# A change to a kernel

A Trainium2 kernel in Tile. Each change is traced through the code before it is run; then its result is given, and at the end why.

## The inputs

From the reference program:

~~~python
D_MODEL = 1024
BATCH = 1
SEQ = 1024
DEPTH = 1
HGRN_WIDTH = D_MODEL
HGRN_HEADS = 8
HGRN_EXPAND = HGRN_WIDTH // HGRN_HEADS
HGRN_HEAD_V = HGRN_WIDTH // HGRN_HEADS
HGRN_FDIM = HGRN_HEADS * HGRN_EXPAND
GLA_HEADS = 4
GLA_KEY = D_MODEL // 2
GLA_VAL = D_MODEL
GLA_HEAD_K = GLA_KEY // GLA_HEADS
GLA_HEAD_V = GLA_VAL // GLA_HEADS
GLA_GATE_RANK = 16
GLA_GATE_TAU = 16.0
N_BRANCH = 2
CHUNK = 64
EPS = 1e-6
F_FLOOR = 1e-20
IN_SPLITS = (HGRN_FDIM, HGRN_FDIM, HGRN_WIDTH, HGRN_WIDTH,
             GLA_KEY, GLA_KEY, GLA_VAL, GLA_VAL,
             GLA_GATE_RANK,
             N_BRANCH * D_MODEL)
D_IN = sum(IN_SPLITS)
IN_OFFSETS = tuple(int(v) for v in np.cumsum(IN_SPLITS)[:-1])
kernel_name = "hybrid_hgrn2_gla_adaln"
_drawn_inputs = setup_inputs
def setup_inputs(seed: int = 0) -> dict:
    key = jax.random.key(seed)
    ks = jax.random.split(key, 16)
    f32 = jnp.float32
    nrm = lambda k, shape, s: jax.random.normal(k, shape, f32) * s
    return {
        "x": nrm(ks[0], (BATCH, SEQ, D_MODEL), 1.0),
        "c": nrm(ks[1], (BATCH, D_MODEL), 1.0),
        "ada_w": nrm(ks[2], (DEPTH, D_MODEL, 3 * D_MODEL), 0.5 * D_MODEL ** -0.5),
        "ada_b": nrm(ks[3], (DEPTH, 3 * D_MODEL), 0.01),
        "norm_w": 1.0 + nrm(ks[4], (DEPTH, D_MODEL), 0.02),
        "w_in": nrm(ks[5], (DEPTH, D_MODEL, D_IN), D_MODEL ** -0.5),
        "hgrn_lb_logits": nrm(ks[6], (DEPTH, HGRN_FDIM), 0.5),
        "hgrn_norm_w": 1.0 + nrm(ks[7], (DEPTH, HGRN_WIDTH), 0.02),
        "gla_alpha_w": nrm(ks[8], (DEPTH, GLA_GATE_RANK, GLA_KEY), GLA_GATE_RANK ** -0.5),
        "gla_alpha_b": nrm(ks[9], (DEPTH, GLA_KEY), 0.1),
        "gla_norm_w": 1.0 + nrm(ks[10], (DEPTH, GLA_HEAD_V), 0.02),
        "w_branch": nrm(ks[11], (DEPTH, N_BRANCH, HGRN_WIDTH, D_MODEL), HGRN_WIDTH ** -0.5),
        "w_out": nrm(ks[12], (DEPTH, D_MODEL, D_MODEL), D_MODEL ** -0.5),
        "final_norm_w": 1.0 + nrm(ks[13], (D_MODEL,), 0.02),
    }
def setup_inputs(seed=0):
    import zlib
    import numpy as np
    out = dict(_drawn_inputs(seed))
    spreads = {}
    factors = {'ada_b': 8.0,
     'norm_w': 8.0,
     'hgrn_norm_w': 8.0,
     'gla_alpha_b': 8.0,
     'gla_norm_w': 8.0,
     'final_norm_w': 2.741}
    for name, (base, spread) in spreads.items():
        noise = np.random.default_rng([zlib.crc32(name.encode()), seed]).standard_normal(out[name].shape)
        drawn = base * np.exp(spread * noise) if base else spread * noise
        out[name] = __import__('jax').numpy.asarray(drawn.astype(out[name].dtype))
    for name, factor in factors.items():
        out[name] = (out[name] * factor).astype(out[name].dtype)
    return out
~~~

## The kernel

This version passes the check below. Parts that the changes do not touch are left out, as marked.

~~~python
from collections import deque
from contextlib import ExitStack
import concourse.bass as bass
import concourse.tile as tile
from concourse import mybir
from concourse.masks import make_identity
from concourse._compat import with_exitstack
# ... lines 8 to 13 stand in the diff
D = 1024
T = 1024
KT = D // P
NCH = T // P
EPS = 1e-6
F_FLOOR = 1e-20
TAU = 16.0
# ... lines 21 to 26 stand in the diff
        self.free_list = deque(range(n))
        self.owner = {}
        self.serial = 0
        self.low = n
    def get(self, shape, dtype=F32):
        if not self.free_list:
            self.dump()
        i = self.free_list.popleft()
        self.low = min(self.low, len(self.free_list))
        self.serial += 1
        t = self.pool.tile([P] + list(shape), dtype, tag=f"s{i}", name=f"b{self.serial}")
        import sys; self.owner[id(t)] = (i, t, f'{sys._getframe(1).f_code.co_name}:{sys._getframe(1).f_lineno}')
        return t
    def dump(self):
        import traceback, collections
        print(collections.Counter(w for _,_,w in self.owner.values()))
    def free(self, *tiles):
        for t in tiles:
            i, _, _ = self.owner.pop(id(t))
            self.free_list.append(i)
@with_exitstack
def hybrid_trunk_kernel(
    ctx: ExitStack,
    tc: tile.TileContext,
    x, c, ada_w, ada_b, norm_w, w_in, lb_logits, hgrn_norm_w,
    alpha_w, alpha_b, gla_norm_w, w_branch, w_out, final_norm_w,
    out,
):
    nc = tc.nc
    x2, o2 = x[0], out[0]
    w_in2 = w_in[0]
    cp = ctx.enter_context(tc.tile_pool(name="const", bufs=1))
    sp = ctx.enter_context(tc.tile_pool(name="slots", bufs=1))
    dp = ctx.enter_context(tc.tile_pool(name="dram", bufs=1, space=bass.MemoryType.DRAM))
    ps_d = ctx.enter_context(tc.tile_pool(name="ps_d", bufs=2, space=bass.MemoryType.PSUM))
    ps_s = ctx.enter_context(tc.tile_pool(name="ps_s", bufs=1, space=bass.MemoryType.PSUM))
    ps_m = ctx.enter_context(tc.tile_pool(name="ps_m", bufs=2, space=bass.MemoryType.PSUM))
    S = Slots(sp, N_SLOTS)
    cnt = [0]
    def dtile():
        cnt[0] += 1
        return ps_d.tile([P, T], F32, tag="d", name=f"pd{cnt[0]}")
    def mtile():
# ... lines 70 to 75 stand in the diff
    nc.gpsimd.memset(ones, 1.0)
# ... lines 77 to 106 stand in the diff
    ssx = cp.tile([P, NCH], F32, name="ssx")
    rsx = cp.tile([P, NCH], F32, name="rsx")
    modv = cp.tile([P, 2, KT], F32, name="modv")
    amul = cp.tile([P, KT], F32, name="amul")
    def split(src, hi=None, lo=None):
        if hi is None:
            hi = S.get(list(src.shape[1:]), F32R)
            lo = S.get(list(src.shape[1:]), F32R)
# ... lines 115 to 146 stand in the diff
        parts = []
        for kk in range(KT // kq):
            b = S.get([kq, 2, nd * P])
            for half in range(2):
                c0 = half * D + d0 * P
                nc.sync.dma_start(b[:, :, half, :], ada_w[0, kk * kq * P:(kk + 1) * kq * P, c0:c0 + nd * P].rearrange(
                    "(k p) f -> p k f", p=P))
            parts.append(b)
# ... lines 155 to 167 stand in the diff
                o = pm[:, half * nd + i:half * nd + i + 1]
                for k in range(on_pe):
# ... lines 170 to 180 stand in the diff
    wb_hi = [S.get([4, 256], F32R) for _ in range(2)]
    wb_lo = [S.get([4, 256], F32R) for _ in range(2)]
    def wg(part, k, f):
        wa, wb = ((wa_hi, wb_hi), (wa_lo, wb_lo))[part]
        if f < 4:
# ... lines 186 to 198 stand in the diff
    def qk_out(f, half, ps):
        dst = qk_t[f][:, half * 512:half * 512 + 512]
        if f < 4:
            nc.scalar.activation(dst, ps, AF.Copy, scale=P ** -0.5)
        else:
            nc.vector.tensor_copy(dst, ps)
    def make_ga(half):
        pg = mtile()
        nc.vector.memset(pg, 0.0)
        for r in range(2):
            for j in range(4):
                d = r * 4 + j
                nc.tensor.matmul(pg[32 * j:32 * j + 16, :], wga[:, d, :], hT[half, d // 2][:, d % 2, :],
                                 start=(r == 0), stop=(r == 1))
        nc.scalar.copy(ga4[:, half * 512:half * 512 + 512], pg)
# ... lines 214 to 245 stand in the diff
        nc.gpsimd.dma_start(aw4[32 * j:32 * j + 16, :], alpha_w[0])
    make_ga(0)
# ... lines 248 to 258 stand in the diff
                pd = dtile()
            ps = pd[:, (f % 2) * 512:(f % 2) * 512 + 512]
            for d in range(KT):
# ... lines 262 to 268 stand in the diff
    oml = cp.tile([P, 8], F32, name="oml")
# ... lines 270 to 275 stand in the diff
        nc.scalar.activation(lb, lb, AF.Exp)
        nc.vector.tensor_copy(lsm, lb)
        nc.vector.reciprocal(lsm, lsm)
        nc.vector.tensor_mul(lb, lb, lsm)
        nc.vector.tensor_sub(lb, lb, lb)
        nc.vector.tensor_scalar(lb, lb, 0.0, 1.0, ALU.max, ALU.min)
        nc.vector.tensor_scalar(oml, lb, -1.0, 1.0, ALU.mult, ALU.add)
    eye32 = cp.tile([P, 32], F32, name="eye32")
    nc.gpsimd.tensor_add(eye32, ident[:, 0:32], ident[:, 32:64])
    nc.gpsimd.tensor_add(eye32, eye32, ident[:, 64:96])
    nc.gpsimd.tensor_add(eye32, eye32, ident[:, 96:128])
# ... lines 287 to 293 left out
    for n in (1, 4):
        m = cp.tile([P, 8 // n, 6, n], F32, name=f"mask{n}")
# ... lines 296 to 300 left out
        masks[n] = m.bitcast(I32)
    m = cp.tile([P, 1, 16], F32, name="mask16")
    nc.gpsimd.memset(m, 1.0)
    band(m[0:32], 16, 32, 1, 0)
# ... lines 305 to 314 stand in the diff
        raw = S.get([KT, P])
        nc.sync.dma_start(raw[:, :, 0:w], src.rearrange("(k p) f -> p k f", p=P))
        return raw, w
    def split_feat(lw):
        raw, w = lw
        hi = S.get([KT, P], F32R)
        lo = S.get([KT, P], F32R)
        split(raw[:, :, 0:w], hi[:, :, 0:w], lo[:, :, 0:w])
        S.free(raw)
        return hi, lo
    def mm_feat(wt, rhs, ps, w=P):
        hi, lo = wt
        r_hi, r_lo = rhs
        for k in range(KT):
            n = 0
            for a, b in ((hi, r_hi), (hi, r_lo), (lo, r_hi)):
                for th in range(2):
                    nc.tensor.matmul(ps[0:w, th * 512:(th + 1) * 512], a[:, k, 0:w],
                                     b[k][:, th * 512:(th + 1) * 512],
                                     start=(k == 0 and n == 0), stop=(k == KT - 1 and n == 2))
                n += 1
            yield
    class Feat:
        raws, parts = 1, 2
        def __init__(self, src, rhs, done, w=P):
            self.src, self.rhs, self.done, self.w = src, rhs, done, w
        def load(self):
            self.lw = load_feat(self.src, self.w)
        def prep(self):
            self.wt = split_feat(self.lw)
        def run(self):
            ps = dtile()
            yield from mm_feat(self.wt, self.rhs(), ps, self.w)
            S.free(*self.wt)
            self.done(ps)
    class Vblk:
        raws, parts = 2, 4
        def __init__(self, col, done):
            self.col, self.done = col, done
        def load(self):
            self.raw = []
            for kk in range(2):
                b = S.get([4, 256])
                nc.sync.dma_start(b, w_in2[kk * 512:(kk + 1) * 512, self.col:self.col + 256].rearrange(
                    "(k p) f -> p k f", p=P))
                self.raw.append(b)
        def prep(self):
            self.wt = []
            for b in self.raw:
                hi = S.get([4, 256], F32R)
                lo = S.get([4, 256], F32R)
                split(b, hi, lo)
                self.wt.append((hi, lo))
                S.free(b)
        def run(self):
            v = [S.get([4, 256]) for _ in range(2)]
            for g in range(2):
                ps = dtile()
                for i in range(4):
                    t = g * 4 + i
                    for k in range(KT):
                        hi, lo = self.wt[k // 4]
                        lh, ll = h_hi[k][:, t * P:(t + 1) * P], h_lo[k][:, t * P:(t + 1) * P]
                        o = ps[:, i * 256:(i + 1) * 256]
                        nc.tensor.matmul(o, lh, hi[:, k % 4, :], start=(k == 0), stop=False)
                        nc.tensor.matmul(o, lh, lo[:, k % 4, :], start=False, stop=False)
                        nc.tensor.matmul(o, ll, hi[:, k % 4, :], start=False, stop=(k == KT - 1))
                        if k % 4 == 3:
                            yield
                nc.scalar.copy(v[g].rearrange("p a b -> p (a b)"), ps)
            for hi, lo in self.wt:
                S.free(hi, lo)
            self.done(v)
    rhs_h = lambda: (h_hi, h_lo)
    def attention(q, k, f, v, vo, V, post):
        nvh = V // P
# ... lines 391 to 449 left out
        for c0 in range(0, 1):
            for g in range(2):
                pg = px[:, g:16:2]
# ... lines 453 to 463 left out
        for n in (16, 32, 64):
# ... lines 465 to 486 left out
            nxt = tot[:, off:off + nb]
# ... lines 488 to 490 left out
            if n == 16:
                cpr(blk[:, :, 16:32], bc(masks[16], [NCH, 16]),
                    sc_ps[:, 512:640].rearrange("p (c t) -> p c t", c=NCH))
                for j in range(4):
                    nc.scalar.copy(scT[32 * j:32 * j + 32, :, 32 * j:32 * j + 32], blk[32 * j:32 * j + 32])
            elif n == 32:
                for hf in range(2):
                    nc.scalar.copy(scT[64 * hf:64 * hf + 32, :, 64 * hf + 32:64 * hf + 64],
                                   sc_ps[64 * hf:64 * hf + 32, 0:256].rearrange("p (c t) -> p c t", c=NCH))
            else:
                nc.scalar.copy(scT[0:64, :, 64:128], sc_ps[0:64, 512:1024].rearrange("p (c t) -> p c t", c=NCH))
            yield 2.5 if n == 16 else 2
        kT = S.get([NCH, P])
        for g in range(2):
            nt = 4 if g == 0 else 3
            pt = mtile()
            for i in range(nt):
                ch = g * 4 + i
                nc.tensor.transpose(pt[:, i * P:(i + 1) * P], k[:, ch * P:(ch + 1) * P], ident)
            nc.scalar.copy(kT[:, g * 4:g * 4 + nt, :].rearrange("p c s -> p (c s)"), pt[:, 0:nt * P])
        S.free(k)
        yield 1.5
        per = 512 // V
        spp = 1024 // V
        st = [S.get([1024]) for _ in range((7 + spp - 1) // spp)]
        def state(ch):
            return st[(ch - 1) // spp][:, ((ch - 1) % spp) * V:((ch - 1) % spp + 1) * V]
# ... lines 518 to 520 left out
        while ch < NCH - 1:
            g = min(per, NCH - 1 - ch)
            pu = mtile()
            for i in range(g):
                nc.tensor.matmul(pu[:, i * V:(i + 1) * V], kT[:, ch + i, :], vch(ch + i), start=True, stop=True)
            for i in range(g):
                u = pu[:, i * V:(i + 1) * V]
                if ch + i == 0:
                    nc.vector.tensor_copy(state(1), u)
                else:
                    nc.vector.scalar_tensor_tensor(state(ch + i + 1), state(ch + i), cur[:, ch + i:ch + i + 1], u,
                                                   ALU.mult, ALU.add)
# ... lines 533 to 540 stand in the diff
                    o = po[:, i * P:(i + 1) * P]
                    nc.tensor.matmul(o, vch(ch)[:, vh * P:(vh + 1) * P], scT[:, ch, :], start=True, stop=(ch == 0))
                    if ch:
                        nc.tensor.matmul(o, state(ch)[:, vh * P:(vh + 1) * P], q[:, ch * P:(ch + 1) * P],
                                         start=False, stop=True)
                post(vh, half, po)
                yield 1.5
        S.free(q, *st)
    class Stream:
        def __init__(self):
            self.jobs = []
            self.loaded = self.prepped = 0
            self.side = deque()
        def ahead(self, i, loads, preps):
# ... lines 555 to 567 stand in the diff
        def go(self, loads=2, preps=1):
            for i, job in enumerate(self.jobs):
                self.ahead(i, loads, 0)
                for u, _ in enumerate(job.run()):
                    if u == 3:
                        self.ahead(i, loads, preps)
                    self.weave(1)
            self.jobs_done()
        def weave(self, units):
# ... lines 577 to 580 left out
            while entry[1] <= 0:
                try:
                    entry[1] += next(entry[0])
# ... lines 584 to 586 left out
        def jobs_done(self):
            while self.side:
                for _ in self.side.popleft()[0]:
                    pass
    stream = Stream()
    J = stream.jobs
    y_g = [None] * 8
# ... lines 594 to 599 stand in the diff
                pz = mtile()
                nc.tensor.matmul(pz, aw4[:, h * P:(h + 1) * P], ga4[:, th * 512:(th + 1) * 512],
                                 start=True, stop=True)
                nc.scalar.activation(zb[:, th * 512:(th + 1) * 512], pz, AF.Identity,
                                     bias=vec[:, R_AB + h:R_AB + h + 1])
            nc.vector.tensor_scalar_min(m, zb, 0.0)
            nc.vector.scalar_tensor_tensor(zb, m, 2.0, zb, ALU.mult, ALU.subtract)
            nc.scalar.activation(zb, zb, AF.Exp)
            nc.scalar.activation(zb, zb, AF.Ln, bias=one_t)
            nc.vector.tensor_sub(m, m, zb)
# ... lines 610 to 617 stand in the diff
        def f(ps):
            s = S.get([T])
            nc.scalar.activation(s, ps, AF.Sigmoid)
# ... lines 621 to 623 left out
    def gla_attention(h):
        qk = g_state
        v = qk.pop(("v", h))
        g = {}
# ... lines 628 to 644 stand in the diff
            sl = slice(half * 512, half * 512 + 512)
            pn = mtile()
            nc.tensor.matmul(pn, ones, sq[0][:, sl], start=True, stop=True)
            nc.scalar.activation(rst[:, sl], pn, AF.Sqrt, bias=eps_t, scale=1.0 / 256)
        for half in range(4):
            sl = slice(half * 256, half * 256 + 256)
            nc.vector.reciprocal(rst[:, sl], rst[:, sl])
            for vh in range(2):
                nc.vector.tensor_mul(g[vh][:, sl], g[vh][:, sl], rst[:, sl])
            yield 1.5
        for vh in range(2):
            y_g[2 * h + vh] = g[vh]
        S.free(*sq.values())
    def gla_k_done(h):
        def f(ps):
            t = S.get([T])
# ... lines 661 to 665 left out
    def start_side(gen, wait=1):
        stream.side.append([gen, wait])
    class First:
        raws, parts = 0, 0
        def load(self):
            pass
        def prep(self):
            pass
        def run(self):
            pz = first_group()
            for i, _ in enumerate(pz):
                if i == 2:
                    make_ga(1)
                    start_side(alpha_side())
                yield
    J.append(First())
    for h in range(4):
        if h >= 2:
            J.append(Feat(col(C_GK + h * P), rhs_h, gla_k_done(h)))
        J.append(Feat(col(C_GZ + h * 256), rhs_h, silu_done(g_state, ("z", h, 0))))
        J.append(Feat(col(C_GZ + h * 256 + P), rhs_h, silu_done(g_state, ("z", h, 1))))
# ... lines 687 to 689 left out
        J.append(Vblk(C_GV + h * 256, v_done))
    gate1 = {}
    t1 = [None] * 8
    def mg_done(store, d):
        def f(ps):
            s = S.get([T])
# ... lines 696 to 698 left out
    def split_y(src, hi, lo):
        for i in range(8):
            if hi[i] is None and src[i] is not None:
                hi[i], lo[i] = split(src[i])
                S.free(src[i])
                src[i] = None
    def rhs_yg():
        while stream.side:
            for _ in stream.side.popleft()[0]:
                pass
# ... lines 709 to 711 left out
    t1_dram = dp.tile([KT - KEEP, P, T], F32, name="t1_dram")
    def ug_done(d):
        def f(ps):
            s = gate1.pop(d)
            nc.vector.tensor_mul(s, s, ps)
            if d >= KEEP:
                nc.gpsimd.dma_start(t1_dram[d - KEEP], s)
                S.free(s)
            else:
                t1[d] = s
# ... lines 722 to 734 stand in the diff
    ssq = [None]
    def hq_done(h):
        return silu_done(h_state, ("q", h))
    def hf_done(h):
        def fn(ps):
            f, k = S.get([T]), S.get([T])
            nc.scalar.activation(f, ps, AF.Sigmoid)
            nc.scalar.activation(k, ps, AF.Sigmoid, scale=-1.0)
            nc.vector.tensor_scalar(f, f, oml[:, h:h + 1], lb[:, h:h + 1], ALU.mult, ALU.add)
# ... lines 744 to 748 left out
    def hgrn_attention(h):
        st = h_state
        v = st[("v", h // 2)]
        y = [None]
# ... lines 753 to 767 stand in the diff
        else:
            nc.gpsimd.tensor_add(ssq[0], ssq[0], sq[0])
            S.free(sq[0])
    for h in range(8):
# ... lines 772 to 777 stand in the diff
        def z_done(ps, h=h):
            silu_done(h_state, ("z", h))(ps)
            start_side(hgrn_attention(h))
        J.append(Feat(col(C_HZ + h * P), rhs_h, z_done))
    gate0 = {}
    m_hi, m_lo = [None] * 8, [None] * 8
    mg32 = [None] * 8
    rst_h = [None]
    def rhs_yh():
        while stream.side:
            for _ in stream.side.popleft()[0]:
                pass
        split_y(y_h, yh_hi, yh_lo)
        if rst_h[0] is None:
            rst_h[0] = S.get([T])
            for half in range(2):
                sl = slice(half * 512, half * 512 + 512)
                pn = mtile()
                nc.tensor.matmul(pn, ones, ssq[0][:, sl], start=True, stop=True)
                nc.scalar.activation(rst_h[0][:, sl], pn, AF.Sqrt, bias=eps_t, scale=1.0 / D)
            for i in range(4):
                sl = slice(i * 256, i * 256 + 256)
                nc.vector.reciprocal(rst_h[0][:, sl], rst_h[0][:, sl])
            S.free(ssq[0])
        return yh_hi, yh_lo
    mg0_left = [8]
    def mg0_done(d):
        def f(ps):
            mg_done(gate0, d)(ps)
            mg0_left[0] -= 1
            if mg0_left[0] == 0:
                S.free(*h_hi, *h_lo)
        return f
    def uh_done(d):
        def f(ps):
            s = gate0.pop(d)
            if d + 1 >= KEEP and d + 1 < KT:
                t1[d + 1] = S.get([T])
# ... lines 816 to 819 left out
            S.free(t1[d])
            mg32[d] = s
            if mg0_left[0] == 0:
                split_y(mg32, m_hi, m_lo)
# ... lines 824 to 895 stand in the diff
def kernel(**inputs):
    import numpy as _np
    import concourse.bacc as _bacc
# ... lines 899 to 903 left out
    for name in _INS:
        a = _np.ascontiguousarray(inputs[name])
        arrays[f"in_{name}_dram"] = a
        args.append(nc.dram_tensor(f"in_{name}_dram", a.shape, _mybir.dt.from_np(a.dtype), kind="ExternalInput").ap())
    for i, (shape, dtype) in enumerate(_OUTS):
        dt = _mybir.dt.from_np(_np.dtype(dtype))
        args.append(nc.dram_tensor(f"out_{i}_dram", shape, dt, kind="ExternalOutput").ap())
# ... lines 911 to 915 left out
~~~

## The check

Each version is built for the chip and then run in the instruction-level simulator with its race detector on. The run must end, and the outputs must be finite and agree with the reference within bounds. A version can fail by a data race, a semaphore race, a deadlock, NaN or inf, wrong values, a read of memory that it has not written, or a refusal by the build. The simulator fills memory that was never written with NaN and refuses most reads of bytes that still belong to an earlier tile. Tile gives a tile its slot at its first write; tiles of one tag take their slots in the order in which the code first writes them, while other ready work may be reordered; a deadlock over slots is found when the kernel is built.

## Change 1, to the kernel above

~~~diff
--- before.py
+++ after.py
@@ -8,6 +8,7 @@
 F32 = mybir.dt.float32
 F32R = mybir.dt.float32r
 I32 = mybir.dt.int32
+BF16 = mybir.dt.bfloat16
 AF = mybir.ActivationFunctionType
 ALU = mybir.AluOpType
 P = 128
@@ -21,6 +22,7 @@
 C_HQ, C_HF, C_HI, C_HZ = 0, 1024, 2048, 3072
 C_GQ, C_GK, C_GV, C_GZ, C_GA, C_MG = 4096, 4608, 5120, 6144, 7168, 7184
 N_SLOTS = 46
+WARM = 24
 class Slots:
     def __init__(self, pool, n):
         self.pool = pool
@@ -70,6 +72,14 @@
         cnt[0] += 1
         return ps_m.tile([P, 512], F32, tag="m", name=f"pm{cnt[0]}")
     sc_ps = ps_s.tile([P, T], F32, name="sc_ps")
+    order = ExitStack()
+    order.enter_context(tc.manual_schedule(engines={
+        mybir.EngineType.PE, mybir.EngineType.Activation, mybir.EngineType.DVE}))
+    wm = cp.tile([P, 512], BF16, name="wm")
+    nc.vector.memset(wm, 0.0)
+    def keep_warm(n):
+        for _ in range(n):
+            nc.tensor.matmul(sc_ps[:, 0:512], wm[:, 0:P], wm, start=True, stop=True)
     ident = cp.tile([P, P], F32, name="ident")
     make_identity(nc, ident)
     ones = cp.tile([P, P], F32, name="ones")
@@ -77,30 +87,43 @@
     eps_t = cp.tile([P, 1], F32, name="eps_t")
     nc.gpsimd.memset(eps_t, EPS)
     one_t = ones[:, 0:1]
-    rows = cp.tile([64, P], F32, name="rows")
-    R_SH, R_SC, R_NW, R_LB, R_HN, R_AB, R_GN, R_C = 0, 8, 16, 24, 32, 40, 44, 46
-    nrow = 54
-    def row_load(r0, src, n):
-        nc.gpsimd.dma_start(rows[r0:r0 + n, :], src.rearrange("(r p) -> r p", p=P))
-    row_load(R_C, c[0], 8)
-    row_load(R_SH, ada_b[0, 0:2 * D], 16)
-    row_load(R_NW, norm_w[0], 8)
-    row_load(R_LB, lb_logits[0], 8)
-    row_load(R_HN, hgrn_norm_w[0], 8)
-    row_load(R_AB, alpha_b[0], 4)
-    row_load(R_GN, gla_norm_w[0], 2)
+    R_C, R_SH, R_SC, R_NW = 0, 8, 16, 24
+    R_LB, R_HN, R_AB, R_GN = 32, 40, 48, 52
+    rows_c = cp.tile([8, P], F32, name="rows_c")
+    rows_a = cp.tile([24, P], F32, name="rows_a")
+    rows_b = cp.tile([22, P], F32, name="rows_b")
+    vec = cp.tile([P, 54], F32, name="vec")
+    def row_load(eng, dst, src):
+        eng.dma_start(dst, src.rearrange("(r p) -> r p", p=P))
     def load_x(t):
         b = S.get([D])
         nc.sync.dma_start(b, x2[t * P:(t + 1) * P, :])
         return b
+    row_load(nc.sync, rows_c, c[0])
     x_t = [load_x(t) for t in range(4)]
-    pv = mtile()
-    nc.tensor.transpose(pv[:, 0:nrow], rows[0:nrow, :], ident[0:nrow, 0:nrow])
-    vec = cp.tile([P, nrow], F32, name="vec")
-    nc.vector.tensor_copy(vec, pv[:, 0:nrow])
+    row_load(nc.scalar, rows_a[0:16, :], ada_b[0, 0:2 * D])
+    row_load(nc.scalar, rows_a[16:24, :], norm_w[0])
+    row_load(nc.gpsimd, rows_b[0:8, :], lb_logits[0])
+    row_load(nc.gpsimd, rows_b[8:16, :], hgrn_norm_w[0])
+    row_load(nc.gpsimd, rows_b[16:20, :], alpha_b[0])
+    row_load(nc.gpsimd, rows_b[20:22, :], gla_norm_w[0])
+    def vec_rows(rows, n, at):
+        pv = mtile()
+        i = nc.tensor.transpose(pv[:, 0:n], rows, ident[0:n, 0:n])
+        nc.vector.tensor_copy(vec[:, at:at + n], pv[:, 0:n])
+        return i
+    keep_warm(4)
+    vec_rows(rows_c, 8, R_C)
     cs = cp.tile([P, KT], F32, name="cs")
     nc.scalar.activation(cs, vec[:, R_C:R_C + 8], AF.Sigmoid)
+    warm = cp.tile([P, 1], F32, name="warm")
+    nc.scalar.activation(warm, cs[:, 0:1], AF.Sqrt)
     nc.vector.tensor_mul(cs, cs, vec[:, R_C:R_C + 8])
+    scT = cp.tile([P, NCH, P], F32, name="scT")
+    blk = cp.tile([P, NCH, 32], F32, name="blk")
+    xb = cp.tile([P, 32, 80], F32, name="xb")
+    scT_f = scT.rearrange("p c t -> p (c t)")
+    xb_f = xb.rearrange("p b c -> p (b c)")
     h_hi = [S.get([T], F32R) for _ in range(KT)]
     h_lo = [S.get([T], F32R) for _ in range(KT)]
     hT = {}
@@ -115,32 +138,31 @@
         nc.scalar.copy(hi, src)
         nc.vector.tensor_sub(lo, src, hi.bitcast(F32))
         return hi, lo
-    def norm_x(half, xs):
-        for i, xt in enumerate(xs):
-            t = half * 4 + i
-            junk = S.get([D])
-            nc.scalar.activation(junk, xt, AF.Square, accum_out=ssx[:, t:t + 1])
-            S.free(junk)
-            nc.scalar.activation(rsx[:, t:t + 1], ssx[:, t:t + 1], AF.Sqrt, bias=eps_t, scale=1.0 / D)
-            nc.vector.reciprocal(rsx[:, t:t + 1], rsx[:, t:t + 1])
-            nc.vector.tensor_scalar_mul(xt, xt, rsx[:, t:t + 1])
-    def transpose_x(half, xs):
-        for d in range(KT):
-            if d % 2 == 0:
-                hT[half, d // 2] = S.get([2, 512])
-            pt = mtile() if half == 0 or d % 2 == 0 else mtile()
-            for i in range(4):
-                nc.tensor.transpose(pt[:, i * P:(i + 1) * P], xs[i][:, d * P:(d + 1) * P], ident)
-            dst = hT[half, d // 2][:, d % 2, :]
-            if d % 2:
-                nc.vector.tensor_copy(dst, pt)
-            else:
-                nc.scalar.copy(dst, pt)
-        S.free(*xs)
-    def make_h(half, d):
+    def norm_x(half, i, xt):
+        t = half * 4 + i
+        acc, r = ssx[:, t:t + 1], rsx[:, t:t + 1]
+        junk = S.get([D])
+        if i % 2:
+            nc.vector.scalar_tensor_tensor(junk, xt, 1.0, xt, ALU.mult, ALU.mult, accum_out=acc)
+        else:
+            nc.scalar.activation(junk, xt, AF.Square, accum_out=acc)
+        S.free(junk)
+        nc.scalar.activation(r, acc, AF.Sqrt, bias=eps_t, scale=1.0 / D)
+        nc.vector.reciprocal(r, r)
+        nc.vector.tensor_scalar_mul(xt, xt, r)
+    def transpose_x(half, xs, d):
+        if d % 2 == 0:
+            hT[half, d // 2] = S.get([2, 512])
+        pt = mtile()
+        for i in range(4):
+            nc.tensor.transpose(pt[:, i * P:(i + 1) * P], xs[i][:, d * P:(d + 1) * P], ident)
+        if d == KT - 1:
+            S.free(*xs)
+        return pt
+    def make_h(half, d, pt):
         b = hT[half, d // 2][:, d % 2, :]
         sl = slice(half * 512, half * 512 + 512)
-        nc.scalar.activation(b, b, AF.Identity, bias=modv[:, 0, d:d + 1], scale=amul[:, d:d + 1])
+        nc.scalar.activation(b, pt, AF.Identity, bias=modv[:, 0, d:d + 1], scale=amul[:, d:d + 1])
         split(b, h_hi[d][:, sl], h_lo[d][:, sl])
     def load_mod(d0, nd):
         kq = 4 // nd
@@ -155,13 +177,15 @@
         return parts
     def make_mod(d0, nd, parts, on_pe):
         kq = 4 // nd
-        acc = S.get([2, nd * P])
+        acc = scT_f[:, (d0 // 2 % 2) * 512:(d0 // 2 % 2) * 512 + 2 * nd * P].rearrange("p (a f) -> p a f", a=2)
         for k in range(on_pe, KT):
             src = parts[k // kq][:, k % kq]
             if k == on_pe:
                 nc.vector.tensor_scalar_mul(acc, src, cs[:, k:k + 1])
             else:
                 nc.vector.scalar_tensor_tensor(acc, src, cs[:, k:k + 1], acc, ALU.mult, ALU.add)
+            if k % 4 == 3:
+                yield
         pm = mtile()
         for half in range(2):
             for i in range(nd):
@@ -170,11 +194,14 @@
                     nc.tensor.matmul(o, parts[k // kq][:, k % kq, half, i * P:(i + 1) * P], cs[:, k:k + 1],
                                      start=(k == 0), stop=False)
                 nc.tensor.matmul(o, acc[:, half, i * P:(i + 1) * P], one_t, start=(on_pe == 0), stop=True)
-        S.free(acc, *parts)
+        S.free(*parts)
         nc.vector.tensor_add(modv[:, :, d0:d0 + nd], pm[:, 0:2 * nd].rearrange("p (a b) -> p a b", a=2),
                              vec[:, R_SH:R_SH + 16].rearrange("p (a b) -> p a b", a=2)[:, :, d0:d0 + nd])
         nc.vector.scalar_tensor_tensor(amul[:, d0:d0 + nd], modv[:, 1, d0:d0 + nd], 1.0,
                                        vec[:, R_NW + d0:R_NW + d0 + nd], ALU.add, ALU.mult)
+    def drain(gen):
+        for _ in gen:
+            pass
     NG = 6
     wa_hi = [S.get([2, 512], F32R) for _ in range(4)]
     wa_lo = [S.get([2, 512], F32R) for _ in range(4)]
@@ -186,13 +213,12 @@
             return wa[k // 2][:, k % 2, f * P:(f + 1) * P]
         return wb[k // 4][:, k % 4, (f - 4) * P:(f - 3) * P]
     def load_wg(k):
-        raw = S.get([NG * P])
+        raw = xb_f[:, (k % 3) * 768:(k % 3) * 768 + 768]
         nc.sync.dma_start(raw, w_in[0, k * P:(k + 1) * P, C_GQ:C_GQ + NG * P])
         return raw
     def prep_wg(k, raw):
         split(raw[:, 0:512], wa_hi[k // 2][:, k % 2, :], wa_lo[k // 2][:, k % 2, :])
         split(raw[:, 512:768], wb_hi[k // 4][:, k % 4, :], wb_lo[k // 4][:, k % 4, :])
-        S.free(raw)
     g_state = {}
     wga = cp.tile([P, KT, 16], F32, name="wga")
     nc.gpsimd.dma_start(wga, w_in[0, :, C_GA:C_GA + 16].rearrange("(k p) f -> p k f", p=P))
@@ -214,32 +240,61 @@
         S.free(*[hT[half, i] for i in range(4)])
     blocks = [(0, 1), (1, 1), (2, 2), (4, 2), (6, 2)]
     mods, raws = {}, {}
-    def loads(bi):
-        d0, nd = blocks[bi]
-        mods[bi] = load_mod(d0, nd)
-        for k in range(d0, d0 + nd):
-            raws[k] = load_wg(k)
-    loads(0)
-    norm_x(0, x_t)
-    transpose_x(0, x_t)
+    def load_mods(bi):
+        mods[bi] = load_mod(*blocks[bi])
+    def load_w(k):
+        raws[k] = load_wg(k)
+    for bi in range(3):
+        load_mods(bi)
+        load_w(bi)
+    for i in range(4):
+        norm_x(0, i, x_t[i])
+    keep_warm(WARM)
+    vec_rows(rows_a, 24, R_SH)
+    drain(make_mod(0, 1, mods.pop(0), 4))
+    pts = {}
+    pts[0] = transpose_x(0, x_t, 0)
+    make_h(0, 0, pts.pop(0))
+    prep_wg(0, raws.pop(0))
+    load_w(3)
+    load_mods(3)
+    drain(make_mod(1, 1, mods.pop(1), 0))
+    pts[1] = transpose_x(0, x_t, 1)
     acc0 = [dtile(), dtile()]
     accs = [acc0[f // 2][:, (f % 2) * 512:(f % 2) * 512 + 512] for f in range(4)]
     accs += [sc_ps[:, 0:512], sc_ps[:, 512:1024]]
-    for bi, (d0, nd) in enumerate(blocks):
-        if bi + 1 < len(blocks):
-            loads(bi + 1)
-        else:
-            x_t = [load_x(t) for t in range(4, 8)]
-        make_mod(d0, nd, mods.pop(bi), 4 if bi == 0 else 1)
-        for d in range(d0, d0 + nd):
-            make_h(0, d)
-            prep_wg(d, raws.pop(d))
-            if d == KT - 1:
-                norm_x(1, x_t)
-            for f in range(NG):
-                for n, (a, b) in enumerate(((0, h_hi), (1, h_hi), (0, h_lo))):
-                    nc.tensor.matmul(accs[f], wg(a, d, f), b[d][:, 0:512],
-                                     start=(d == 0 and n == 0), stop=(d == KT - 1 and n == 2))
+    nxt = iter(range(2, len(blocks)))
+    cur_mod = None
+    for d in range(KT):
+        if d + 1 < KT:
+            make_h(0, d + 1, pts.pop(d + 1))
+            prep_wg(d + 1, raws.pop(d + 1))
+            if d + 4 < KT:
+                load_w(d + 4)
+            if d == 2:
+                load_mods(4)
+            if d == 4:
+                x_t2 = [load_x(t) for t in range(4, 8)]
+        if d % 2 == 0 and d < 6:
+            bi = 2 + d // 2
+            cur_mod = make_mod(*blocks[bi], mods.pop(bi), 0)
+        if d >= 5 and d < 7:
+            for i in (0, 1):
+                norm_x(1, (d - 5) * 2 + i, x_t2[(d - 5) * 2 + i])
+        for f in range(NG):
+            for n, (a, b) in enumerate(((0, h_hi), (1, h_hi), (0, h_lo))):
+                nc.tensor.matmul(accs[f], wg(a, d, f), b[d][:, 0:512],
+                                 start=(d == 0 and n == 0), stop=(d == KT - 1 and n == 2))
+            if f == 2 and cur_mod is not None:
+                next(cur_mod, None)
+        if d % 2 == 0 and cur_mod is not None:
+            pass
+        if cur_mod is not None and d == 0:
+            drain(cur_mod)
+        elif cur_mod is not None and d % 2:
+            drain(cur_mod)
+        if d + 2 < KT:
+            pts[d + 2] = transpose_x(0, x_t, d + 2)
     ga4, aw4 = S.get([T]), S.get([512])
     nc.gpsimd.memset(aw4, 0.0)
     for j in range(4):
@@ -248,11 +303,13 @@
     qk_t = [S.get([T]) for _ in range(NG)]
     for f in range(NG):
         g_state[("q", f) if f < 4 else ("k", f - 4)] = qk_t[f]
-    transpose_x(1, x_t)
-    for f in range(NG):
         qk_out(f, 0, accs[f])
+    pts[0] = transpose_x(1, x_t2, 0)
     for d in range(KT):
-        make_h(1, d)
+        if d + 1 < KT:
+            pts[d + 1] = transpose_x(1, x_t2, d + 1)
+        make_h(1, d, pts.pop(d))
+    order.close()
     def first_group():
         for f in range(NG):
             if f % 2 == 0:
@@ -262,7 +319,8 @@
                 for n, (a, b) in enumerate(((0, h_hi), (1, h_hi), (0, h_lo))):
                     nc.tensor.matmul(ps, wg(a, d, f), b[d][:, 512:1024],
                                      start=(d == 0 and n == 0), stop=(d == KT - 1 and n == 2))
-                yield
+                if d % 2:
+                    yield
             qk_out(f, 1, ps)
         S.free(*wa_hi, *wa_lo, *wb_hi, *wb_lo)
     lb = cp.tile([P, 8], F32, name="lb")
@@ -270,6 +328,7 @@
     lmx = cp.tile([P, 8], F32, name="lmx")
     lsm = cp.tile([P, 8], F32, name="lsm")
     def lower_bound():
+        tc.keep_in_program_order(vec_rows(rows_b, 22, R_LB))
         logit = vec[:, R_LB:R_LB + 8]
         nc.vector.tensor_copy(lmx, logit)
         nc.vector.tensor_sub(lb, logit, lmx)
@@ -305,10 +364,7 @@
     for qd in range(1, 4):
         nc.gpsimd.tensor_copy(m[32 * qd:32 * qd + 32], m[0:32])
     masks[16] = m.bitcast(I32)
-    scT = cp.tile([P, NCH, P], F32, name="scT")
     nc.gpsimd.memset(scT, 0.0)
-    blk = cp.tile([P, NCH, 32], F32, name="blk")
-    xb = cp.tile([P, 32, 80], F32, name="xb")
     tots = [cp.tile([P, 376], F32, name=f"tot{i}") for i in range(2)]
     head_no = [0]
     def load_feat(src, w=P):
@@ -533,8 +589,8 @@
             ch += g
             yield 1.5
         S.free(kT)
-        for half in range(2):
-            for vh in range(nvh):
+        for vh in range(nvh):
+            for half in range(2):
                 po = mtile()
                 for i in range(4):
                     ch = half * 4 + i
@@ -555,13 +611,13 @@
             room = lambda: len(S.free_list)
             while self.loaded < min(len(self.jobs), i + 1 + loads):
                 job = self.jobs[self.loaded]
-                if self.loaded > i and room() < job.raws + 1:
+                if self.loaded > i and room() < job.raws + 4:
                     break
                 job.load()
                 self.loaded += 1
             while self.prepped < min(self.loaded, i + 1 + preps):
                 job = self.jobs[self.prepped]
-                if self.prepped > i and room() < job.parts:
+                if self.prepped > i and room() < job.parts + 1:
                     break
                 job.prep()
                 self.prepped += 1
@@ -594,6 +650,7 @@
     yg_hi, yg_lo = [None] * 8, [None] * 8
     alphas = {}
     def alpha_side():
+        lower_bound()
         for h in range(4):
             zb, m = S.get([T]), S.get([T])
             for th in range(2):
@@ -610,8 +667,6 @@
             nc.scalar.activation(m, m, AF.Exp, scale=1.0 / TAU)
             S.free(zb)
             alphas[h] = m
-            if h == 0:
-                lower_bound()
             yield 4
         S.free(ga4, aw4)
     def silu_done(store, key):
@@ -628,17 +683,15 @@
         sq = {}
         def post(vh, half, po):
             if half == 0:
-                g[vh] = S.get([T])
+                g[vh] = qk.pop(("z", h, vh))
                 sq[vh] = S.get([T])
             sl = slice(half * 512, half * 512 + 512)
             nc.scalar.activation(sq[vh][:, sl], po, AF.Square)
             nc.vector.scalar_tensor_tensor(g[vh][:, sl], po, vec[:, R_GN + vh:R_GN + vh + 1],
-                                           qk[("z", h, vh)][:, sl], ALU.mult, ALU.mult)
+                                           g[vh][:, sl], ALU.mult, ALU.mult)
         yield from attention(qk.pop(("q", h)), qk.pop(("k", h)), alphas[h], v, 0, 256, post)
         S.free(*v)
         nc.gpsimd.tensor_add(sq[0], sq[0], sq[1])
-        for vh in range(2):
-            S.free(qk.pop(("z", h, vh)))
         yield 2.5
         rst = sq[1]
         for half in range(2):
@@ -722,13 +775,34 @@
             if d == 7:
                 S.free(*yg_hi, *yg_lo)
         return f
-    LOOK = 3
+    LOOK = 4
     for d in range(LOOK):
         J.append(Feat(col(C_MG + D + d * P), rhs_h, mg_done(gate1, d)))
     for d in range(8):
         J.append(Feat(w_branch[0, 1, :, d * P:(d + 1) * P], rhs_yg, ug_done(d)))
         if d + LOOK < 8:
             J.append(Feat(col(C_MG + D + (d + LOOK) * P), rhs_h, mg_done(gate1, d + LOOK)))
+    gate_b = [None]
+    def gate_side():
+        gacc, gbias = S.get([D]), S.get([D])
+        nc.sync.dma_start(gbias[0:1, :], ada_b[0:1, 2 * D:3 * D])
+        for k in range(KT):
+            b = S.get([D])
+            nc.sync.dma_start(b, ada_w[0, k * P:(k + 1) * P, 2 * D:3 * D])
+            if k == 0:
+                nc.vector.tensor_scalar_mul(gacc, b, cs[:, 0:1])
+            else:
+                nc.vector.scalar_tensor_tensor(gacc, b, cs[:, k:k + 1], gacc, ALU.mult, ALU.add)
+            S.free(b)
+            yield 1
+        gate_b[0] = S.get([D])
+        for half in range(2):
+            sl = slice(half * 512, half * 512 + 512)
+            pg = mtile()
+            nc.tensor.matmul(pg, ones, gacc[:, sl], start=True, stop=False)
+            nc.tensor.matmul(pg, ones[0:1, :], gbias[0:1, sl], start=False, stop=True)
+            nc.scalar.copy(gate_b[0][:, sl], pg)
+        S.free(gacc, gbias)
     h_state = {}
     y_h = [None] * 8
     yh_hi, yh_lo = [None] * 8, [None] * 8
@@ -753,15 +827,14 @@
         sq = [None]
         def post(vh, half, po):
             if half == 0:
-                y[0], sq[0] = S.get([T]), S.get([T])
+                y[0], sq[0] = st.pop(("z", h)), S.get([T])
             sl = slice(half * 512, half * 512 + 512)
             nc.scalar.activation(sq[0][:, sl], po, AF.Square)
             nc.vector.scalar_tensor_tensor(y[0][:, sl], po, vec[:, R_HN + h:R_HN + h + 1],
-                                           st[("z", h)][:, sl], ALU.mult, ALU.mult)
+                                           y[0][:, sl], ALU.mult, ALU.mult)
         yield from attention(st.pop(("q", h)), st.pop(("k", h)), st.pop(("f", h)), v, (h % 2) * P, P, post)
         if h % 2:
             S.free(*v)
-        S.free(st.pop(("z", h)))
         y_h[h] = y[0]
         if ssq[0] is None:
             ssq[0] = sq[0]
@@ -772,6 +845,8 @@
         if h % 2 == 0:
             def v_done2(v, h=h):
                 h_state[("v", h // 2)] = v
+                if h == 0:
+                    start_side(gate_side())
             J.append(Vblk(C_HI + h * P, v_done2))
         J.append(Feat(col(C_HQ + h * P), rhs_h, hq_done(h)))
         J.append(Feat(col(C_HF + h * P), rhs_h, hf_done(h)))
@@ -824,72 +899,72 @@
             if d == 7:
                 S.free(*yh_hi, *yh_lo, rst_h[0])
         return f
-    LOOK2 = 2
+    LOOK2 = 3
     for d in range(LOOK2):
         J.append(Feat(col(C_MG + d * P), rhs_h, mg0_done(d)))
     for d in range(8):
         J.append(Feat(w_branch[0, 0, :, d * P:(d + 1) * P], rhs_yh, uh_done(d)))
         if d + LOOK2 < 8:
             J.append(Feat(col(C_MG + (d + LOOK2) * P), rhs_h, mg0_done(d + LOOK2)))
-    stream.go()
-    gacc = S.get([D])
-    for k in range(KT):
-        b = S.get([D])
-        nc.sync.dma_start(b, ada_w[0, k * P:(k + 1) * P, 2 * D:3 * D])
-        if k == 0:
-            nc.vector.tensor_scalar_mul(gacc, b, cs[:, 0:1])
-        else:
-            nc.vector.scalar_tensor_tensor(gacc, b, cs[:, k:k + 1], gacc, ALU.mult, ALU.add)
-        S.free(b)
-    gbias = S.get([D])
-    nc.sync.dma_start(gbias[0:1, :], ada_b[0:1, 2 * D:3 * D])
-    fnw = S.get([D])
-    nc.sync.dma_start(fnw, final_norm_w.partition_broadcast(P))
-    gate_b = S.get([D])
-    for half in range(2):
-        sl = slice(half * 512, half * 512 + 512)
-        pg = mtile()
-        nc.tensor.matmul(pg, ones, gacc[:, sl], start=True, stop=False)
-        nc.tensor.matmul(pg, ones[0:1, :], gbias[0:1, sl], start=False, stop=True)
-        nc.scalar.copy(gate_b[:, sl], pg)
-    S.free(gacc, gbias)
-    xr = []
-    for t in range(NCH):
-        b = S.get([D])
-        nc.sync.dma_start(b, x2[t * P:(t + 1) * P, :])
-        xr.append(b)
     sso = cp.tile([P, NCH, 2], F32, name="sso")
     rso = cp.tile([P, NCH], F32, name="rso")
-    for half in range(2):
-        sl = slice(half * 512, half * 512 + 512)
-        wt = []
-        for kk in range(4):
-            raw = S.get([2, 512])
-            nc.sync.dma_start(raw, w_out[0, kk * 256:(kk + 1) * 256, sl].rearrange("(k p) f -> p k f", p=P))
-            hi, lo = split(raw)
-            S.free(raw)
-            wt.append((hi, lo))
-        for t in range(NCH):
-            po = dtile()[:, 0:512]
-            for k in range(KT):
-                hi, lo = wt[k // 2]
-                lh, ll = m_hi[k][:, t * P:(t + 1) * P], m_lo[k][:, t * P:(t + 1) * P]
-                nc.tensor.matmul(po, lh, hi[:, k % 2, :], start=(k == 0), stop=False)
-                nc.tensor.matmul(po, lh, lo[:, k % 2, :], start=False, stop=False)
-                nc.tensor.matmul(po, ll, hi[:, k % 2, :], start=False, stop=(k == KT - 1))
-            tmp = S.get([512])
-            nc.vector.tensor_mul(tmp, po, gate_b[:, sl])
-            nc.vector.tensor_add(xr[t][:, sl], xr[t][:, sl], tmp)
-            nc.scalar.activation(tmp, xr[t][:, sl], AF.Square, accum_out=sso[:, t, half:half + 1])
-            S.free(tmp)
-            if half == 1:
-                nc.vector.tensor_add(rso[:, t:t + 1], sso[:, t, 0:1], sso[:, t, 1:2])
-                nc.scalar.activation(rso[:, t:t + 1], rso[:, t:t + 1], AF.Sqrt, bias=eps_t, scale=1.0 / D)
-                nc.vector.reciprocal(rso[:, t:t + 1], rso[:, t:t + 1])
-                nc.vector.scalar_tensor_tensor(xr[t], xr[t], rso[:, t:t + 1], fnw, ALU.mult, ALU.mult)
-                nc.sync.dma_start(o2[t * P:(t + 1) * P, :], xr[t])
-        for hi, lo in wt:
-            S.free(hi, lo)
+    xr = [None] * NCH
+    fnw = [None]
+    class OutBlk:
+        raws, parts = 4, 8
+        def __init__(self, half):
+            self.half, self.sl = half, slice(half * 512, half * 512 + 512)
+        def load(self):
+            self.raw = []
+            for kk in range(4):
+                b = S.get([2, 512])
+                nc.sync.dma_start(b, w_out[0, kk * 256:(kk + 1) * 256, self.sl].rearrange("(k p) f -> p k f", p=P))
+                self.raw.append(b)
+        def prep(self):
+            self.wt = []
+            for b in self.raw:
+                self.wt.append(split(b))
+                S.free(b)
+        def run(self):
+            half, sl = self.half, self.sl
+            if half == 0:
+                fnw[0] = S.get([D])
+                nc.sync.dma_start(fnw[0], final_norm_w.partition_broadcast(P))
+                xr[0] = load_x(0)
+            for t in range(NCH):
+                if half == 0 and t + 1 < NCH:
+                    xr[t + 1] = load_x(t + 1)
+                po = dtile()[:, 0:512]
+                for k in range(KT):
+                    hi, lo = self.wt[k // 2]
+                    lh, ll = m_hi[k][:, t * P:(t + 1) * P], m_lo[k][:, t * P:(t + 1) * P]
+                    nc.tensor.matmul(po, lh, hi[:, k % 2, :], start=(k == 0), stop=False)
+                    nc.tensor.matmul(po, lh, lo[:, k % 2, :], start=False, stop=False)
+                    nc.tensor.matmul(po, ll, hi[:, k % 2, :], start=False, stop=(k == KT - 1))
+                r = xr[t][:, sl]
+                tmp = blk.rearrange("p c t -> p (c t)") if False else xb_f[:, (t % 2) * 512:(t % 2) * 512 + 512]
+                nc.vector.tensor_mul(tmp, po, gate_b[0][:, sl])
+                nc.vector.tensor_add(r, r, tmp)
+                junk = xb_f[:, 1024 + (t % 2) * 512:1024 + (t % 2) * 512 + 512]
+                nc.scalar.activation(junk, r, AF.Square, accum_out=sso[:, t, half:half + 1])
+                f = fnw[0]
+                if half == 0:
+                    nc.vector.tensor_mul(r, r, f[:, sl])
+                else:
+                    rs = rso[:, t:t + 1]
+                    nc.vector.tensor_add(rs, sso[:, t, 0:1], sso[:, t, 1:2])
+                    nc.scalar.activation(rs, rs, AF.Sqrt, bias=eps_t, scale=1.0 / D)
+                    nc.vector.reciprocal(rs, rs)
+                    nc.scalar.activation(xr[t][:, 0:512], xr[t][:, 0:512], AF.Copy, scale=rs)
+                    nc.sync.dma_start(o2[t * P:(t + 1) * P, 0:512], xr[t][:, 0:512])
+                    nc.vector.scalar_tensor_tensor(r, r, rs, f[:, sl], ALU.mult, ALU.mult)
+                    nc.sync.dma_start(o2[t * P:(t + 1) * P, 512:1024], r)
+                yield
+            for hi, lo in self.wt:
+                S.free(hi, lo)
+    J.append(OutBlk(0))
+    J.append(OutBlk(1))
+    stream.go()
 _INS = ['x', 'c', 'ada_w', 'ada_b', 'norm_w', 'w_in', 'hgrn_lb_logits', 'hgrn_norm_w',
         'gla_alpha_w', 'gla_alpha_b', 'gla_norm_w', 'w_branch', 'w_out', 'final_norm_w']
 _OUTS = [((1, 1024, 1024), 'float32')]
~~~

### Trace

1. The hunks, in the diff's order.
- Constants: adds `BF16` and `WARM`.
- Opening: `manual_schedule` over PE, Activation and DVE; `wm`, `keep_warm` into `sc_ps[:, 0:512]`.
- Rows: `rows` becomes `rows_c`, `rows_a`, `rows_b`; `vec` is renumbered; `scT`, `blk` and `xb` are allocated earlier.
- Normalisation: `norm_x` takes one tile, `transpose_x` returns a PSUM tile of tag `m`, and `make_h` reads that tile.
- `make_mod`: becomes a generator, with `acc` in `scT_f`.
- `load_wg`: raw data moves to three regions of `xb_f`.
- First half: the loop over blocks becomes a loop over `d` with lookahead; the second half gets `pts` lookahead too.
- `first_group`: fewer yields. `lower_bound`: moved, with its own `vec_rows`.
- Attention: output loops swapped, z tile reused as g/y; Stream thresholds raised; LOOK 4 and LOOK2 3.
- `gate_side`: new side generator. The tail becomes two `OutBlk` jobs.

2. Row indices. `rows_c` fills `vec` 0:8, `rows_a` (16 rows of ada_b and 8 of norm_w) fills 8:32, and `rows_b` (8+8+4+2=22) fills 32:54. These match R_SH=8, R_SC=16, R_NW=24, R_LB=32, R_HN=40, R_AB=48, R_GN=52. `rows_b` reaches `vec` in `lower_bound()`, the first statement of `alpha_side`, ahead of the R_AB read. The indices agree.

3. Warm matmuls. `wm` is bf16 in SBUF, is memset before use, and gives a 512-column fp32 output in one bank. The later accumulation in `accs[4]` begins with `start=(d == 0 and n == 0)`, which clears the bits and overwrites. This closes.

4. Could SBUF run out? Slots: 46*4096 = 188416 bytes. Printed const tiles: ident, ones, wm 2048; eps 32; three row tiles 1536; vec 224; cs, warm 64; scT 4096; blk 1024; xb 10240; ssx, rsx, modv, amul 160; wga 512; lb, lmx, lsm, oml 128; eye32 128; masks 192+192+64; tots 3008; sso, rso 96. These sum to 23744. The total is 212160, against about 208 KiB in the Trainium skill's SBUF page. The printed tiles fit by about 700 bytes. Lines 287 to 293 are left out, so any further tile there is not counted.

5. Temporary regions. `xb` has 32*80 = 2560 elements, and `load_wg` reaches 3*768 = 2304. k=3 reuses region 0 after `prep_wg(0, ...)` in the code. `acc` uses scT columns 0:256 for blocks 0 and 1, 512:1024 for block 2, 0:512 for block 3 and 512:1024 for block 4. `load_w(3)` follows `prep_wg(0)`, and `load_w(d + 4)` follows `prep_wg(d + 1)`, the same region mod 3. Tile orders these overlaps.

6. PSUM tag `m`, two slots, with engines held in program order. Is a third tile first written before an older one is last read? pts[0] is read by `make_h(0, 0)` before the pm of block 1. pts[1] is read at the head of d=0, before the pm of block 2. In the second half pts[0] and pts[1] are both live, then `make_h(1, 0)` reads pts[0] before pts[2] is written. No cycle appears here.

7. Slots in the opening phase. h 16, x 4, weights 12 and mods 2+2+4 make 40. With hT[0,0] and block 3, after block 0 is freed, the count is 43. At d=2, block 4 and hT bring it to 43. At d=4, x_t2 and hT bring it to 44, and a junk tile at d=5 makes 45. That stays within 46, and each free follows the last use in code order.

8. Who writes `modv` and `amul` before each `make_h`? Blocks are (0,1), (1,1), (2,2), (4,2), (6,2). Before the loop, `drain(make_mod(0, ...))` and `drain(make_mod(1, ...))` write columns 0 and 1.
- d=0: `make_h(0, 1, ...)` reads column 1, which is written. `cur_mod` is block 2. `next` at f=2 runs k=0..3, and `if cur_mod is not None and d == 0: drain(cur_mod)` finishes it, so columns 2 and 3 are written.
- d=1: `make_h(0, 2)` reads column 2, which is written. The generator is already exhausted.
- d=2: `make_h(0, 3)` reads column 3, which is written. `cur_mod` becomes block 3, (4,2). `next` at f=2 runs k=0..3 and stops at the first `yield`. After the f loop, `d == 0` is false and `d % 2` is 0, so nothing drains. The `if d % 2 == 0 ...` before it holds only `pass`. pts[4] is transposed.
- d=3: the head of the body issues `make_h(0, 4, pts.pop(4))`. That activation takes `bias=modv[:, 0, 4:5], scale=amul[:, 4:5]`.

9. Could something else have written columns 4 by then? The only writers are the two vector instructions at the end of `make_mod`, after the second `yield`. For block 3 that point is reached only by the drain at the end of d=3. `modv` and `amul` are single const tiles without a memset. Tile tracks dependencies by trace order, so the later write is ordered after this read, not before it. Manual order on Activation and DVE keeps that too.

10. The same happens at d=5: `make_h(0, 6)` reads column 6, while block 4, started at d=4, is drained at the end of d=5. Columns 5 and 7 are read at d=4 and d=6, after their drains.

11. Consequence. Column 4 of both tiles holds the simulator's NaN fill; no earlier tile owned those bytes. The activation gives NaN over all of `hT[0, 2][:, 0, :]`, `split` copies it to `h_hi[4]` and `h_lo[4]` columns 0:512, and the d=4 matmuls add it to every one of the six accumulators.

12. Remaining places. In `gate_side`, `gbias[0:1, :]` is the only part read, and its DMA writes it. The z reuse in `post` is an in-place elementwise write over the same slice. Swapping the loops keeps half 0 first for each vh, so `g[vh]` exists at half 1. `OutBlk` uses xb_f up to 2048 of 2560. `gate_b[0]` is set because `rhs_yh` empties `stream.side` before the output blocks.

13. Weighing. The use of modulation columns 4 and 6 before they are written is certain on every schedule and comes early. The space margin of about 700 bytes depends on unprinted lines and is only possible. The root is a read of never-written bytes, but those bytes are filled with NaN instead of being refused as another tile's, so the forecast is a NaN appearing in the first-half h for chunk 4. A report as an unwritten read is the second candidate.

Verdict before the run: it produces NaN or inf (chance of passing: 3 in 100).

### Result

The version read memory that it had not written, or went out of bounds.

~~~text
RuntimeError: Attempt to read data for sbuf tensor modv_138 (id: 41) accessed memory that's uninitialized
~~~

## Trying a fix

Step 8 found it: `modv_138` is the const tile `modv`, whose column 4 `make_h(0, 4, ...)` reads at d=3 before block 3 is drained; step 10 gives column 6 at d=5. The repair must finish each block in its starting iteration, so one drain condition covers both columns.

~~~diff
--- before.py
+++ after.py
@@ -290,5 +290,5 @@
         if d % 2 == 0 and cur_mod is not None:
             pass
-        if cur_mod is not None and d == 0:
+        if cur_mod is not None and d % 2 == 0:
             drain(cur_mod)
         elif cur_mod is not None and d % 2:
~~~

Blocks 2, 3 and 4 now finish at the ends of d=0, 2 and 4, before columns 2, 4 and 6 are read at d=1, 3 and 5. Each `pm` comes after the previous `pts` tile is read and before the next transpose, so tag `m` stays within two slots. Parts are freed earlier, so slot counts do not rise. A hidden fault in the reordered attention, the accumulator output of `norm_x` or the output jobs remains possible; a pass is likely. Chance of passing: 83 in 100.

The patched version passed the check.

The pass confirms that closing each block in the iteration that starts it cures the fault; the patched version was not run on a chip. The try's "must finish each block in its starting iteration" is stricter than the rule: a drain at the head of d=3 and of d=5, ahead of `make_h`, would also put the write before the read. The patch gives up issuing block 3's products for k=4 to 7 among the d=3 accumulator matmuls and its closing matmuls and vector writes after them, and the same for block 4 at d=5. Generators and lookahead stay. The `elif` drain now meets only exhausted generators. No hunk was tested alone.

## Why change 1 failed

The rule, from the check's description and the message, is that a value read from an SBUF tile to compute with, as `make_h` reads `modv` here, needs a write earlier in the traced order; Tile orders a later write behind the read and cannot supply the value. Before the change, `make_mod` was a plain function that ran to its end before the first `make_h(0, d)` of its block.

A chip would be harmed (not run): the activation would take leftover SBUF values as bias and scale, so first-half h for d=4 and d=6 would be wrong.

The trace in hindsight. The trace had the cause right but not the form: its verdict was NaN or inf, and the simulator refused the read.

Steps 8 and 10 decided it, and the passing patch, which moves only the drain, bears them out.

Step 11 is false in "The activation gives NaN over all of" and the spread after it: the run stopped at the read, before any value spread. Step 13 repeats it in "the forecast is a NaN appearing in the first-half h for chunk 4"; its second candidate, an unwritten read, is what the run reported.

The counts in steps 4 and 7 recompute: 23744, 212160 and 45 slots.

Step 4's doubt over left-out lines is settled: the build fitted. The patched version ran to its end, so the code after the read hid no second fault that this check finds.

To carry over. When a block of work becomes a generator advanced inside a lookahead loop, list for each index the iteration that completes its write and the iteration that first reads it, including block-boundary indices such as 4 and 6 here. When SBUF bytes have no writer before the read, expect this simulator to refuse most such reads at the read itself.
